# A change to a kernel

A Trainium2 kernel in raw Bass. Each change is traced through the code before it is run; then its result is given, and at the end why.

## The inputs

From the reference program:

~~~python
D_MODEL = 1024
BATCH = 1
SEQ = 512
DEPTH = 1
N_META = 16
BLOCK = 128
META_PAD = BLOCK - N_META
RET_HEADS = 4
RET_DK = D_MODEL // 8
RET_DV = D_MODEL // 4
DIFF_HEADS = 8
DIFF_HD = D_MODEL // 16
DIFF_VD = 2 * DIFF_HD
CONV_WIDTH = D_MODEL
CONV_K = 3
N_BRANCH = 3
BRANCH_W = D_MODEL
D_FF = 4 * D_MODEL
EPS = 1e-6
NEG_INF = -1e30
IN_WIDTHS = (RET_HEADS * RET_DK, RET_HEADS * RET_DK, RET_HEADS * RET_DV, RET_HEADS * RET_DV,
             2 * DIFF_HEADS * DIFF_HD, 2 * DIFF_HEADS * DIFF_HD, DIFF_HEADS * DIFF_VD,
             CONV_WIDTH, CONV_WIDTH, CONV_WIDTH, N_BRANCH * D_MODEL)
D_IN = sum(IN_WIDTHS)
GRID_W = 64
CTX_LEN = 256
N_HEADS_NA = 8
HEAD_DIM_NA = 64
WIN_H = 8
WIN_W = 16
NA_QCOLS = 16
NA_KCOLS = 32
N_HEADS_MLA = 8
MLA_Q_RANK = 768
MLA_KV_RANK = 256
MLA_NOPE_DIM = 64
MLA_ROPE_DIM = 32
MLA_V_DIM = 64
D_FF_2 = 2816
ROPE_BASE = 10000.0
RMS_EPS = 1e-6
ATTN_QBLOCK = 128
N_MOD = 9
HALF_STEP = 0.5
NA_WIDTH = N_HEADS_NA * HEAD_DIM_NA
def setup_inputs(seed=0):
    out = dict(first_inputs(seed))
    for name, value in second_inputs(seed + 1).items():
        if name != "x":
            out[name + "_2"] = value
    return out
def setup_inputs(seed=0):
    import zlib
    import numpy as np
    out = dict(_drawn_inputs(seed))
    spreads = {}
    factors = {'diff_subln_w': 7.076,
     'norm2_w': 3.551,
     'final_norm_w': 2.859,
     'norm_g_2': 5.271,
     'b_gate_2': 5.153,
     'g_q_lora_2': 8.0,
     'g_kv_lora_2': 8.0,
     'rpb_2': 8.0}
    for name, (base, spread) in spreads.items():
        noise = np.random.default_rng([zlib.crc32(name.encode()), seed]).standard_normal(out[name].shape)
        drawn = base * np.exp(spread * noise) if base else spread * noise
        out[name] = jnp.asarray(drawn.astype(out[name].dtype))
    for name, factor in factors.items():
        out[name] = (out[name] * factor).astype(out[name].dtype)
    return out
~~~

## The kernel

This version passes the check below. Parts that the changes do not touch are left out, as marked.

~~~python
import math
from contextlib import ExitStack
import numpy as np
import concourse.bass as bass
from concourse import mybir
F32 = mybir.dt.float32
F32R = mybir.dt.float32r
ALU = mybir.AluOpType
ACT = mybir.ActivationFunctionType
AX = mybir.AxisListType.X
P = 128
D = 1024
KC = D // P
SEQ = 512
META = 16
T1 = META + SEQ
CTX = 256
T2 = CTX + SEQ
NT = SEQ // P
EPS = 1e-6
NEG = -1e30
TILES = [(0, META)] + [(META + P * t, P) for t in range(NT)]
RET_H, RET_DK, RET_DV = 4, P, 2 * P
# ... lines 24 to 42 left out
    at = 0
# ... lines 44 to 86 left out
class Count:
    def __init__(self, base, *terms):
        self.base, self.terms = base, terms
    def __add__(self, n):
        return Count(self.base + n, *self.terms)
    @property
    def slot(self):
        return self.base % 2
    def value(self, add=0):
        v = self.base + add
        for reg, step in self.terms:
            v = reg * step + v
        return v
    def turns(self):
        return Count(self.base // 2, *((reg, step // 2) for reg, step in self.terms))
# ... lines 102 to 106 left out
def flat(ap, n):
    names = " ".join(f"d{i}" for i in range(len(ap.shape)))
    return ap.rearrange(f"{names} -> ({names})").rearrange("(r n) -> r n", n=n)
def val(count):
    return count.value() if isinstance(count, Count) else count
# ... lines 112 to 139 left out
G1 = [(0, T1 // 2), (T1 // 2, T1 // 2)]
# ... lines 141 to 143 left out
GM = [(META, SEQ)]
def build(nc, I, out):
    with ExitStack() as ctx:
        def sem(name):
            return ctx.enter_context(nc.semaphore(name))
# ... lines 149 to 151 left out
        def at(name, off, shape, dt=F32):
            return nc.alloc_sbuf_tensor_at(name, [P] + list(shape), dt, offset=base0 + off)
        top = [0]
        def seq(name, shape, dt=F32):
            n = 4 * int(np.prod(shape))
            t = at(name, top[0], shape, dt)
            top[0] += (n + 31) // 32 * 32
            return t
        raw = [seq(f"raw{s}", [KC, P]) for s in range(2)]
        wh = [seq(f"w_hi{s}", [KC, P], F32R) for s in range(2)]
        wl = [seq(f"w_lo{s}", [KC, P], F32R) for s in range(2)]
        const = seq("const", [CONST_N])
        col_a = seq("col_a", [65])
        col_b = seq("col_b", [72])
        col_c = seq("col_c", [72])
        silu_c = seq("silu_c", [KC, 2])
        ada = seq("ada", [72, 2])
# ... lines 169 to 174 stand in the diff
            a, n = _C[name]
            return const[lo:hi, a:a + n]
        ident = cst("ident")
        ones = cst("ones")
        eps_col = cst("eps")
        minus_half = cst("minus_half")
        ACT_B = KC * T1 * 4
        X = at("x1", PH, [KC, T1])
        HH = at("h_hi", PH + ACT_B, [KC, T1], F32R)
        HL = at("h_lo", PH + 2 * ACT_B, [KC, T1], F32R)
        BH = at("branch_hi", PH + 3 * ACT_B, [KC, SEQ], F32R)
        BL = at("branch_lo", PH + 4 * ACT_B, [KC, SEQ], F32R)
        MG = at("merged", PH + 5 * ACT_B, [KC, SEQ])
        SCR = PH + 6 * ACT_B
        tmp = [at(f"tmp{s}", SCR + s * 4 * T1, [T1]) for s in range(2)]
        sqb = [at(f"square{s}", SCR + (2 + s) * 4 * T1, [T1]) for s in range(2)]
        ssq = at("ssq", SCR + 4 * 4 * T1, [T1])
        rstd = at("rstd", SCR + 5 * 4 * T1, [T1])
# ... lines 193 to 199 left out
        ST_W = [T1 - max(q0, META) for q0, _ in TILES]
        ST_AT = [sum(ST_W[:c]) for c in range(5)]
        QT = list(enumerate(TILES))[1:]
# ... lines 203 to 232 left out
        cc = at("conv_c", S1 + 4 * T1, [T1])
        cu = at("conv_u", S1 + 8 * T1, [T1])
        cy = at("conv_y", S1 + 12 * T1, [SEQ])
        sg = at("gate", S1 + 4 * 4 * T1, [SEQ])
# ... lines 237 to 242 stand in the diff
        lam_v = at("lam_v", PH + 3 * ACT_B + 4096 * 5 + 1536, [4, 64])
        lam_p = at("lam_p", PH + 3 * ACT_B + 4096 * 5 + 2560, [2, 64])
        AD = max(SCR_USED + 4 * T1, S1 + 6 * 4 * T1 + 2 * ACT_B)
        araw = [at(f"ada_raw{s}", AD + s * 4096, [2, ADA_W]) for s in range(2)]
# ... lines 247 to 250 left out
        H2H = at("h2_hi", PH + XM, [KC, SEQ], F32R)
        H2L = at("h2_lo", PH + 2 * XM, [KC, SEQ], F32R)
        Y2 = at("y2", PH, [KC, SEQ])
        U2 = PH + 3 * XM
        X2 = at("x2", U2 + 114432, [KC, SEQ])
        UL2 = at("u2_lo", PH + 3 * ACT_B, [KC, SEQ], F32R)
        UH2 = at("u2_hi", PH + 3 * ACT_B + XM, [KC, SEQ], F32R)
# ... lines 258 to 263 left out
        ctxr = [at(f"ctx_rows{t}", PH + 5 * ACT_B + 4096 * t, [D]) for t in range(2)]
        YC = at("ctx_y", PH + 5 * ACT_B, [KC, CTX])
        HCH = at("ctx_h_hi", PH + 5 * ACT_B + XC, [KC, CTX], F32R)
        HCL = at("ctx_h_lo", TOP, [KC, CTX], F32R)
        XCT = at("ctx_x", S1, [KC, CTX])
        UCH = at("ctx_u_hi", PH + 3 * ACT_B, [KC, CTX], F32R)
        UCL = at("ctx_u_lo", PH + 3 * ACT_B + XC, [KC, CTX], F32R)
# ... lines 271 to 273 left out
        wl += [at(f"w_lo{2 + s}", PH + 3 * ACT_B + XM + 4096 * s, [KC, P], F32R) for s in range(2)]
# ... lines 275 to 326 left out
        NG = [at(f"na_merged{s}", PH + s * XC, [KC, CTX]) for s in range(2)]
        orow = [at(f"out_rows{s}", U2 + s * 4096, [D]) for s in range(2)]
        G = [ps(f"unit_acc{s}", 1024) for s in range(2)]
        A = [ps(f"aux{s}", 1024) for s in range(2)]
        raw_landed = [sem(f"raw_landed{s}") for s in range(4)]
        hi_split = sem("hi_split")
        lo_split = sem("lo_split")
        unit_done = sem("unit_done")
        evicted = [sem(f"evicted{s}") for s in range(2)]
# ... lines 336 to 349 stand in the diff
        lam_dve = sem("lam_dve")
        lam_act = sem("lam_act")
        nrm_sq = sem("nrm_sq")
        nrm_add = sem("nrm_add")
        nrm_sum = sem("nrm_sum")
        nrm_root = sem("nrm_root")
        ap_tmp = sem("ap_tmp")
        ap_hi = sem("ap_hi")
        ap_lo = sem("ap_lo")
# ... lines 359 to 392 left out
                return t[lo:rows, 0:n]
            return t[:, :].rearrange("p (s n) -> p s n", s=2)[lo:rows, :, 0:n]
        def like(ap, geo):
            return ap if len(geo) == 1 else two(ap, geo[0][1])
# ... lines 397 to 402 stand in the diff
        def ctx_slot(v):
            return (v.base - U_CX) % 4
        def ctx_kc(r):
            return 6 if r >= 60 else KC
        def ctx_landed(eng, v):
# ... lines 408 to 433 stand in the diff
                if u.terms:
                    alone(sp, sp_passed)
                sp.dma_start(raw[u.slot][:, 0:kc, 0:n], src.rearrange("(k p) n -> p k n", p=P)).then_inc(
                    raw_landed[u.slot], 16)
            def load_ada(q, group, piece):
                sp.wait_ge(ada_used, val(q + 1))
                if q.terms:
                    alone(sp, sp_passed)
                r = piece % 4 * 2 * P
                sp.dma_start(araw[q.slot][:, :, :],
                             I["w_ada_2"][0, r:r + 2 * P, bass.ds(val(group) * ADA_W, ADA_W)].rearrange(
                                 "(k p) n -> p k n", p=P)).then_inc(ada_landed[q.slot], 16)
            def cols(name, at_, n=P, j=None, r0=0, rn=D):
                w = I[name][0] if j is None else I[name][0, j]
                return w[r0:r0 + rn, bass.ds(at_, n)]
            def ret_cols(h, k):
                c, step = ((W_RQ, P), (W_RK, P), (W_RV, 256), (W_RV + P, 256), (W_RG, 256), (W_RG + P, 256))[k]
# ... lines 451 to 456 stand in the diff
            with sp.Fori(0, RET_H - 1) as h:
                for k in range(2, 6):
                    load(Count(U_RET + k, (h, 6)), ret_cols(h, k), KC, P)
                for k in range(2):
# ... lines 461 to 463 left out
            def load_branch(r):
                with sp.Fori(0, 2) as i:
# ... lines 466 to 471 left out
            with sp.Fori(0, DIFF_H // 2) as i:
                for e in range(2):
                    for k, c in enumerate((W_DQ, W_DK, W_DV)):
                        load(Count(U_DIFF + 3 * e + k, (i, 6)), cols("w_in", i * 256 + (c + e * P)), KC, P)
            load_branch(1)
            with sp.Fori(0, 2) as i:
                for e in range(4):
                    for k, c in enumerate((W_CB, W_CC, W_CX)):
# ... lines 480 to 484 left out
            for t in range(2):
                sp.dma_start(ctxr[t][:, :], I["ctx_2"][0, P * t:P * (t + 1), :]).then_inc(ctx_in, 16)
# ... lines 487 to 506 left out
            def ctx_load(u, src, kc):
                if u.terms or u.base - U_CX >= 4:
                    sp.wait_ge(lo_split, val(u + (-3)))
                elif u.base - U_CX < 2:
                    sp.wait_ge(lo_split, val(u + (-1)))
# ... lines 512 to 514 left out
                sp.dma_start(raw[s][:, 0:kc, :], src.rearrange("(k p) n -> p k n", p=P)).then_inc(raw_landed[s], 16)
# ... lines 516 to 552 left out
            def load_rpb():
                src = I["rpb_2"][0]
# ... lines 555 to 592 left out
            for t in range(NT):
                sp.wait_ge(o_cp, t + 1)
                sp.dma_start(grid[16 * t:16 * t + 16, :, :], orow[t % 2][:, :]).then_inc(o_st[t % 2], 16)
            for s in range(2):
                sp.wait_ge(o_st[s], 32)
        @block.tensor
        def _(pe):
            def tr(dst, src, k=P, k0=0):
                return pe.transpose(dst, src, ident[k0:k0 + k, k0:k0 + k])
            def unit(u, hi, lo, geo, kc=KC, n=P, ready=None, part=None, ws=None):
                w_hi, w_lo = (wh[u.slot], wl[u.slot]) if ws is None else (wh[ws], wl[ws])
                k0, k1 = part or (0, kc)
                if k0 == 0:
                    pe.wait_ge(lo_split, val(u + 1))
                    pe.wait_ge(evicted[u.slot], val(u.turns() + 1))
                s = u.slot
                for k in range(k0, k1):
                    if ready is not None:
                        pe.wait_ge(ready[0], ready[1] + k + 1)
                    for i, (w, x) in enumerate(((w_hi, hi), (w_hi, lo), (w_lo, hi))):
                        for j, (a, m) in enumerate(geo):
                            last = pe.matmul(G[s][0:n, 512 * j:512 * j + m], w[:, k, 0:n], x[:, k, a:a + m],
                                             start=(k == 0 and i == 0), stop=(k == kc - 1 and i == 2))
                if k1 == kc:
                    last.then_inc(unit_done, 1)
            norms = [0]
            def sum_squares(src, geo):
                norms[0] += 1
                pe.wait_ge(nrm_add, NSQ[norms[0]])
                for j, (a, m) in enumerate(geo):
# ... lines 623 to 642 stand in the diff
                for k in (1, 2):
                    unit(u + k, HH, HL, G1)
                for s in range(2):
                    pe.wait_ge(evicted[s], val(u.turns() + 2))
                for c, (q0, n) in enumerate(TILES):
                    if c >= 2:
                        pe.wait_ge(r_st, val(Count(c - 1, (h, 5))))
                    w = ST_W[c]
                    pe.matmul(A[c % 2][0:n, 0:w], rk[:, q0:q0 + n], rq[:, SEQ - w:SEQ],
                              start=True, stop=True).then_inc(r_sc, 1)
                unit(u + 3, HH, HL, G1)
# ... lines 654 to 656 left out
                for half in range(2):
                    for t, (q0, n) in reversed(list(enumerate(TILES))):
                        a = (t - 1) * RET_DV + half * P
                        dst = A[1][0:n, half * P:half * P + P] if t == 0 else A[0][:, a:a + P]
                        last = tr(dst, rvT[half][:, q0:q0 + n])
                last.then_inc(r_vt, 1)
                unit(u + 4, HH, HL, GM)
                pe.wait_ge(r_v, val(Count(1, (h, 1))))
                for t, (q0, n) in reversed(QT):
                    dst = A[0][:, (t - 1) * RET_DV:t * RET_DV]
                    for c in range(t, -1, -1):
                        k0, kn = TILES[c]
                        a = ST_AT[c] + q0 - max(k0, META)
                        last = pe.matmul(dst, rST[0:kn, a:a + n], rV[0:kn, c, :], start=(c == t), stop=(c == 0))
                last.then_inc(r_pv, 1)
                unit(u + 5, HH, HL, GM)
                pe.wait_ge(r_y, val(Count(1, (h, 1))))
                for half in range(2):
                    for t, (q0, n) in reversed(QT):
                        a = P * (t - 1)
                        last = tr(A[half][:, a:a + n], rY[:, t - 1, half * P:half * P + P])
# ... lines 678 to 700 left out
            def diff_head(i, e, more):
# ... lines 702 to 708 left out
                def qk(t):
                    q0, n = TILES[t]
# ... lines 711 to 724 left out
                def transpose_p(t):
                    q0, n = TILES[t]
# ... lines 727 to 733 left out
                    tr(meta_pT(t, n), p[0:n, 0:META], n).then_inc(d_tr, 1)
                def pv(t):
                    q0, n = TILES[t]
# ... lines 737 to 751 left out
                for t, (q0, n) in reversed(list(enumerate(TILES))):
                    dst = A[1][0:n, P:2 * P] if t == 0 else A[1][:, 512 + P * (t - 1):512 + P * t]
# ... lines 754 to 1098 left out
        def _(act):
            for s in range(2):
                act.sem_inc(evicted[s], 1)
            def split(v, kc=KC, back=1):
                act.drain()
                landed(act, v)
                if v.terms or v.base >= 2:
                    act.wait_ge(unit_done, val(v + (-back)))
                act.activation(wh[v.slot][:, 0:kc, :], raw[v.slot][:, 0:kc, :], ACT.Copy).then_inc(hi_split, 1)
# ... lines 1108 to 1110 left out
            nsq, nroot, nap = [0], [0], [0]
            def square(chunk, buf, n):
                if nsq[0] >= 2:
                    act.wait_ge(nrm_add, val(nsq[0] - 1))
                act.activation(buf[nsq[0] % 2][:, 0:n], chunk, ACT.Square).then_inc(nrm_sq, 1)
                nsq[0] += 1
            def square_in_turn(chunk, buf, n, i, e):
                act.wait_ge(nrm_add, val(turn(i, nsq[0] - 1 + e, 2)))
                alone(act, act_passed)
                act.activation(buf[(nsq[0] + e) % 2][:, 0:n].unsqueeze(1), chunk, ACT.Square).then_inc(nrm_sq, 1)
            def root(dst, geo, features):
                nroot[0] += 1
                act.drain()
                act.wait_ge(nrm_sum, nroot[0])
                n0 = geo[0][0]
                n1 = geo[-1][0] + geo[-1][1]
                v = dst[:, n0:n1]
                act.activation(like(v, geo), acc(A[0], geo), ACT.Ln, bias=eps_col, scale=1.0 / features)
                act.drain()
                act.activation(v, v, ACT.Exp, scale=-0.5).then_inc(nrm_root, 1)
            def hi_part(dst, src):
# ... lines 1132 to 1150 stand in the diff
                    done(u + k)
                    geo = G1 if k else GM
                    act.activation(like(dst[:, :], geo), acc(G[k % 2], geo), ACT.Copy).then_inc(evicted[k % 2], 1)
                    split(u + k + 2)
                act.wait_ge(r_vt, val(Count(1, (h, 1))))
                act.activation(rV[:, 1:5, :], A[0][:, :].rearrange("p (t n) -> p t n", t=4), ACT.Copy)
                act.activation(rV[0:META, 0, :], A[1][0:META, 0:RET_DV], ACT.Copy).then_inc(r_v, 1)
                for k in (4, 5):
                    done(u + k)
                    act.activation(rg[k - 4][:, :], acc(G[k % 2], GM), ACT.Silu).then_inc(evicted[k % 2], 1)
                    split(u + k + 2)
                for half in range(2):
                    act.wait_ge(r_tmp, val(Count(half + 1, (h, 2))))
                    act.activation(BH[:, bass.ds(h * 2 + half, 1), :], tmp[half][:, 0:SEQ].unsqueeze(1),
                                   ACT.Copy).then_inc(r_hi, 1)
            def merge(r):
                with act.Fori(0, KC) as n:
# ... lines 1168 to 1170 left out
                    act.activation(sg[:, :], acc(G[u.slot], GM), ACT.Sigmoid).then_inc(evicted[u.slot], 1)
                    split(u + 2)
                    split(u + 3)
                    if r == 2:
                        act.wait_ge(mg_add, val(Count(1, (n, 1))))
                        act.activation(MH[:, bass.ds(n, 1), :], MG[:, bass.ds(n, 1), :], ACT.Copy).then_inc(mg_hi, 1)
            merge(0)
            def diff_project(u, k, e):
                v = u + k
                done(v)
                geo = G1 if k else GM
                act.activation(like((dqs[e], dks[e], dvT)[k][:, :], geo), acc(G[v.slot], geo),
                               ACT.Copy).then_inc(evicted[v.slot], 1)
                split(v + 2)
            def diff_head(i, e, more):
# ... lines 1186 to 1191 left out
                def exps(t):
                    q0, n = TILES[t]
                    act.drain()
                    act.wait_ge(d_log, val(cnt(5 - t)))
                    for m in range(2):
                        p = dL[t % 2][m][0:n, 0:q0 + n]
                        last = act.activation(p, p, ACT.Exp, bias=dnb[0:n, t % 2, m:m + 1], scale=0.125,
                                              accum_out=dsum[0:n, t % 2, m:m + 1])
                    last.then_inc(d_exp, 1)
                def copy_pT(t):
                    q0, n = TILES[t]
# ... lines 1203 to 1205 left out
                    act.activation(dT[t % 2][:, 1:t + 1, :],
                                   A[1][:, 512:512 + P * t].rearrange("p (c n) -> p c n", n=P),
                                   ACT.Copy).then_inc(d_at, 1)
                def out_o(t):
                    q0, n = TILES[t]
# ... lines 1211 to 1213 left out
                    act.activation(dsq[:, :], A[1][:, 256:384], ACT.Square,
                                   accum_out=dss[:, t - 1:t]).then_inc(d_o, 1)
                head = i * 2 + e
                act.drain()
                act.activation(dR[:, :], rel[:, :], ACT.Copy,
                               scale=cst("slope8")[:, bass.ds(head, 1)]).then_inc(d_bias, 1)
# ... lines 1220 to 1223 left out
                act.activation(dV[:, 1:5, :], A[1][:, 512:1024].rearrange("p (c n) -> p c n", n=P),
                               ACT.Copy).then_inc(d_v, 1)
# ... lines 1226 to 1239 left out
                act.activation(BH[:, bass.ds(head, 1), :], A[0][:, 0:SEQ].unsqueeze(1), ACT.Copy,
                               scale=small[:, 0:1]).then_inc(d_hi, 1)
# ... lines 1242 to 1251 left out
            with act.Fori(0, KC // 2) as i:
                for e in range(2):
                    u = Count(U_CONV + 3 * e, (i, 6))
                    for k, dst in enumerate((cb, cc)):
# ... lines 1256 to 1258 left out
                        act.activation(like(dst[:, :], geo), acc(G[s], geo), ACT.Copy).then_inc(evicted[s], 1)
# ... lines 1260 to 1262 left out
                    act.activation(BH[:, bass.ds(i * 2 + e, 1), :], cy[:, :].unsqueeze(1), ACT.Copy).then_inc(c_hi, 1)
# ... lines 1264 to 1272 left out
            def ff_up(part):
                with act.Fori(0, 4) as i:
                    for e in range(2):
                        u = count(U_FF + e, (part, 16), (i, 2))
                        done(u)
                        act.activation(sqb[0][:, 0:SEQ], acc(G[u.slot], GM), ACT.Relu).then_inc(ff_r, 1)
                        split(u + 2)
                        act.wait_ge(evicted[u.slot], val(u.turns() + 2))
                        act.activation(BH[:, bass.ds(i * 2 + e, 1), :], sqb[1][:, 0:SEQ].unsqueeze(1),
                                       ACT.Copy).then_inc(ff_hi, 1)
# ... lines 1283 to 1287 left out
            for n in range(KC):
                u = Count(U_FF + 16 * (FF1 // D - 1) + n)
                done(u)
                act.activation(sqb[0][:, 0:SEQ], acc(G[u.slot], GM), ACT.Relu).then_inc(ff_r, 1)
                split(u + 2)
                act.wait_ge(evicted[u.slot], val(u.turns() + 2))
                act.activation(BH[:, n, :], sqb[1][:, 0:SEQ], ACT.Copy).then_inc(ff_hi, 1)
# ... lines 1295 to 1301 left out
            def modulate_chunk(i, shift, e, c, t, hi):
                act.wait_ge(ap_tmp, nap[0] + 1)
# ... lines 1304 to 1314 left out
            def ctx_split(v):
# ... lines 1316 to 1320 left out
                act.activation(wh[s][:, 0:kc, :], raw[s][:, 0:kc, :], ACT.Copy).then_inc(hi_split, 1)
# ... lines 1322 to 1326 left out
            def ctx_up(u, n):
                done(u)
                act.activation(tmc[0][:, :], acc(G[u.slot], GC), ACT.Silu).then_inc(evicted[u.slot], 1)
# ... lines 1330 to 1332 left out
                act.activation(UCH[:, n, :], tmc[1][:, :], ACT.Copy).then_inc(ff_hi, 1)
# ... lines 1334 to 1357 left out
            def squares2(src, ready):
                act.drain()
                act.wait_ge(ap_lo, nap[0])
# ... lines 1361 to 1363 left out
            def swiglu(base, f0, final, chores=None):
                def up(u, n):
                    done(u)
                    act.activation(tm2[0][:, 0:SEQ], acc(G[u.slot], GS), ACT.Silu).then_inc(
# ... lines 1368 to 1371 left out
                    act.activation(UH2[:, bass.ds(n, 1), :], tm2[1][:, 0:SEQ].unsqueeze(1),
                                   ACT.Copy).then_inc(ff_hi, 1)
                act.wait_ge(ap_lo, nap[0])
# ... lines 1375 to 1409 left out
            def na_ctx(k):
# ... lines 1411 to 1413 left out
                dst = kct[:, k, :] if k < 4 else vct[:, k - 4, :] if k < 8 else ckvc[:, k - 8, :] if k < 10 \
                    else mkr[0:QK, 0:CTX]
                act.activation(dst, acc(G[v.slot], GC, rows), ACT.Copy).then_inc(evicted[v.slot], 1)
# ... lines 1417 to 1432 left out
            def na_project(u, k, p):
                v = u + k
                dst = (nqs[p], nks[p], nvT)[k]
                done(v)
                act.activation(dst[:, 0:SEQ], acc(G[v.slot], GS), ACT.Copy).then_inc(evicted[v.slot], 1)
                split(v + 2)
            def low_rank_project(k):
                v = Count(U_LORA + k)
                done(v)
                if k < 2:
                    act.activation(ckvT[:, k, CTX:T2], acc(G[v.slot], GS), ACT.Copy).then_inc(evicted[v.slot], 1)
                    act.activation(ckvT[:, k, 0:CTX], ckvc[:, k, :], ACT.Copy)
                else:
                    act.activation(mkr[0:QK, CTX:T2], acc(G[v.slot], GS, QK), ACT.Copy).then_inc(evicted[v.slot], 1)
                    act.drain().then_inc(k_kr, 1)
                split(v + 2)
            def na_pair(i, p, last_pair):
# ... lines 1450 to 1454 left out
                for s in range(8):
# ... lines 1456 to 1458 left out
                    act.activation(nP[b][:, 0:256], nP[b][:, 0:256], ACT.Exp, bias=nst[:, b, 3:4], scale=0.125,
                                   accum_out=nst[:, b, 4:5])
                    act.activation(nP[b][:, 256:512], A[0][:, 512 * b + 256:512 * b + 512], ACT.Exp,
                                   bias=nst[:, b, 3:4], scale=0.125, accum_out=nst[:, b, 5:6]).then_inc(n_exp, 1)
# ... lines 1463 to 1470 left out
            for c in range(4):
                act.wait_ge(n_ot, c + 1)
                act.activation(NA_OH[:, c, :], A[c % 2][:, 0:SEQ], ACT.Copy).then_inc(n_hi, 1)
# ... lines 1474 to 1481 left out
            for k in range(6):
                u = Count(U_LORA + 3 + k)
                done(u)
                act.activation(cqT[:, k, :], acc(G[u.slot], GS), ACT.Copy).then_inc(evicted[u.slot], 1)
                split(u + 2)
                if k == 0:
                    act.wait_ge(ap_lo, nap[0])
# ... lines 1489 to 1492 left out
            def mla_q(u, e, kc):
                done(u)
                act.activation(mqs[e][0:QK, :], acc(G[u.slot], GS, QK), ACT.Copy).then_inc(evicted[u.slot], 1)
                split(u + 2, kc)
            def mla_kv(u, e, kc):
# ... lines 1498 to 1500 left out
                act.activation(two(mvT[:, :], T2 // 2)[NOPE:P], acc(G[s], G2, P, NOPE), ACT.Copy).then_inc(evicted[s], 1)
                split(u + 2, kc)
            def mla_head(i, e, more):
# ... lines 1504 to 1506 left out
                def exps(t):
# ... lines 1508 to 1510 left out
                    act.activation(mP[b][:, :], A[0][:, 0:T2], ACT.Exp, bias=mst[:, b, 1:2], scale=QK ** -0.5,
                                   accum_out=mst[:, b, 2:3]).then_inc(k_exp, 1)
                exps(0)
                for t in range(NT):
# ... lines 1515 to 1517 left out
                    act.activation(mT[t % 2][:, 0:4, :], A[1][:, 0:512].rearrange("p (c n) -> p c n", n=P),
                                   ACT.Copy).then_inc(k_at, 1)
# ... lines 1520 to 1527 left out
                act.activation(sgn[:, :], acc(G[una.slot], GS), ACT.Sigmoid,
                               bias=col_b[:, bass.ds(i * 2 + (48 + e), 1)]).then_inc(evicted[una.slot], 1)
# ... lines 1530 to 1538 left out
            for c in range(4):
                act.wait_ge(k_ot, c + 1)
                act.activation(ML_OH[:, c, :], A[c % 2][:, 0:SEQ], ACT.Copy).then_inc(k_hi, 1)
            def mla_merge(u, n, kc):
                split(u + 2)
                done(u)
                act.activation(sgl[:, :], acc(G[u.slot], GS), ACT.Sigmoid,
                               bias=col_b[:, bass.ds(n + (48 + KC), 1)]).then_inc(evicted[u.slot], 1)
                split(u + 3, kc)
                act.wait_ge(mg_add, val(turn(n, KC + 1, 1)))
                act.activation(MH2[:, bass.ds(n, 1), :], tm2[0][:, 0:SEQ].unsqueeze(1), ACT.Copy).then_inc(mg_hi, 1)
# ... lines 1550 to 1552 left out
            with act.Fori(0, 4) as i:
                for e in range(2):
                    u = Count(U_OUT2 + e, (i, 2))
                    done(u)
                    act.activation(Y2[:, bass.ds(i * 2 + e, 1), :], acc(G[u.slot], GS).unsqueeze(1),
                                   ACT.Copy).then_inc(evicted[u.slot], 1)
# ... lines 1559 to 1562 left out
            root(rs2, GS, D)
            squares2(X2, lambda c: act.wait_ge(x2_out, 2 * KC + c + 1))
            root(rs2, GS, D)
# ... lines 1566 to 1568 left out
            root(rs2, GS, D)
        @block.gpsimd
        def _(pool):
            pool.wait_ge(const_in, 16)
# ... lines 1573 to 1577 left out
                pool.tensor_tensor(dpow[:, :], dss2[:, :], minus_half[:, 0:NT], ALU.pow).then_inc(d_pow, 1)
            pool.wait_ge(ctx_out, KC)
            pool.memset(YC[:, :, :], 0.0).then_inc(y_zero, 1)
            pool.wait_ge(x2_out, KC)
            pool.memset(Y2[:, :, :], 0.0).then_inc(y_zero, 1)
            pool.memset(rpbT[:, :, :], 0.0).then_inc(rpb_zero, 1)
            for c in range(KC):
                pool.drain()
                pool.wait_ge(nrm_sq, 8 * KC + c + 1)
                if c == 0:
                    pool.tensor_copy(ss2[:, 0:SEQ], tm2[0][:, 0:SEQ]).then_inc(nrm_add, 1)
                else:
                    pool.tensor_tensor(ss2[:, 0:SEQ], ss2[:, 0:SEQ], tm2[c % 2][:, 0:SEQ], ALU.add).then_inc(nrm_add, 1)
            pool.wait_ge(n_tab, 1)
            for e in range(2):
                pool.tensor_copy(nBs[e][:, :, :], nB[:, :, e, :]).then_inc(n_bias, 1)
            with pool.Fori(0, NA_H // 2 - 1) as p:
# ... lines 1595 to 1601 left out
        def _(dve):
            def split(v, kc=KC):
                dve.wait_ge(hi_split, val(v + 1))
                s = v.slot
                dve.tensor_tensor(wl[s][:, 0:kc, :], raw[s][:, 0:kc, :], wh[s][:, 0:kc, :].bitcast(F32),
                                  ALU.subtract).then_inc(lo_split, 1)
# ... lines 1608 to 1610 left out
            nsq, nroot, nap = [0], [0], [0]
            def add_square(dst, buf, n, first):
                b = buf[nsq[0] % 2][:, 0:n]
                nsq[0] += 1
                dve.drain()
                dve.wait_ge(nrm_sq, nsq[0])
                if first:
                    dve.tensor_copy(dst, b).then_inc(nrm_add, 1)
                else:
                    dve.tensor_tensor(dst, dst, b, ALU.add).then_inc(nrm_add, 1)
            def add_in_turn(dst, buf, n, i, e):
                dve.drain()
                dve.wait_ge(nrm_sq, val(turn(i, nsq[0] + 1 + e, 2)))
                dve.tensor_tensor(dst, dst, buf[(nsq[0] + e) % 2][:, 0:n], ALU.add).then_inc(nrm_add, 1)
            def rooted():
                nroot[0] += 1
                dve.drain()
                dve.wait_ge(nrm_root, nroot[0])
            def scaled(chunks, bufs, hi, lo, scale):
                n0 = nap[0]
                def low(c):
                    dve.wait_ge(ap_hi, n0 + c + 1)
                    dve.tensor_tensor(lo(c), bufs(c), hi(c).bitcast(F32), ALU.subtract).then_inc(ap_lo, 1)
                for c in range(chunks):
                    if c >= 2:
                        dve.drain()
                    scale(c, bufs(c)).then_inc(ap_tmp, 1)
                    if c >= 1:
                        low(c - 1)
                low(chunks - 1)
                nap[0] += chunks
                dve.drain()
# ... lines 1643 to 1652 stand in the diff
            dve.tensor_reduce(small[:, 2:4], lam_p[:, :, :], AX, ALU.add).then_inc(lam_dve, 1)
            dve.tensor_scalar(small[:, 0:1], col_a[:, 48:49], 1.0 - LAM_INIT, None, ALU.mult)
# ... lines 1655 to 1673 stand in the diff
                split(u + 2)
                split(u + 3)
                for c, (q0, n) in enumerate(TILES):
                    dve.wait_ge(r_sc, val(Count(c + 1, (h, 5))))
                    w = ST_W[c]
                    d0 = max(q0, META) - q0
# ... lines 1680 to 1697 left out
                for t, _ in QT:
                    last = dve.tensor_scalar(rY[:, t - 1, :], head_psum(t), bag[:, t - 1, 0:1], rpow[:, t - 1:t],
                                             ALU.subtract, ALU.mult)
# ... lines 1701 to 1704 left out
                for half in range(2):
                    dve.tensor_tensor(tmp[half][:, 0:SEQ], A[half][:, 0:SEQ], rg[half][:, :],
                                      ALU.mult).then_inc(r_tmp, 1)
                dve.drain()
                for half in range(2):
                    dve.wait_ge(r_hi, val(Count(half + 1, (h, 2))))
                    dve.tensor_tensor(BL[:, bass.ds(h * 2 + half, 1), :], tmp[half][:, 0:SEQ].unsqueeze(1),
                                      BH[:, bass.ds(h * 2 + half, 1), :].bitcast(F32), ALU.subtract).then_inc(br_lo, 1)
# ... lines 1713 to 1744 left out
            def merge_chunk(r, n, h, e, u):
# ... lines 1746 to 1753 left out
                else:
                    dve.tensor_tensor(tmp[0][:, 0:SEQ], acc(G[s], GS), sg[:, :], ALU.mult).then_inc(evicted[s], 1)
# ... lines 1756 to 1760 left out
                if r == 2:
                    dve.drain()
                    dve.wait_ge(mg_hi, n + 1)
                    dve.tensor_tensor(ML[:, n:n + 1, :], mg, MH[:, n:n + 1, :].bitcast(F32),
                                      ALU.subtract).then_inc(m_lo, 1)
# ... lines 1766 to 1768 left out
            def diff_head(i, e, more):
# ... lines 1770 to 1772 left out
                def logits(t):
                    q0, n = TILES[t]
# ... lines 1775 to 1795 left out
                def combine(t):
                    q0, n = TILES[t]
# ... lines 1798 to 1807 left out
                    dve.scalar_tensor_tensor(out=p0, in0=p0, scalar=drc[0:n, b, 0:1], in1=p1, op0=ALU.mult,
                                             op1=ALU.subtract).then_inc(d_att, 1)
# ... lines 1810 to 1825 left out
                dve.scalar_tensor_tensor(out=BL[:, c, :], in0=A[0][:, 0:SEQ].unsqueeze(1), scalar=small[:, 0:1],
                                         in1=BH[:, c, :].bitcast(F32), op0=ALU.mult,
                                         op1=ALU.subtract).then_inc(br_lo, 1)
# ... lines 1829 to 1839 left out
            for h in range(2):
                for e in range(4):
# ... lines 1842 to 1865 left out
                    dve.tensor_tensor(BL[:, c, :], cy[:, :].unsqueeze(1), BH[:, c, :].bitcast(F32),
                                      ALU.subtract).then_inc(br_lo, 1)
# ... lines 1868 to 1870 left out
            for n in range(KC):
# ... lines 1872 to 1874 left out
                dve.tensor_tensor(x, acc(G[u.slot], GS), x, ALU.add).then_inc(evicted[u.slot], 1)
# ... lines 1876 to 1883 left out
            def ff_up(part, final):
                for n in range(KC):
# ... lines 1886 to 1894 left out
                    dve.tensor_tensor(BL[:, n, :], sqb[1][:, 0:SEQ], BH[:, n, :].bitcast(F32),
                                      ALU.subtract).then_inc(ff_lo, 1)
# ... lines 1897 to 1921 left out
            def scale_part(c, t, x, r):
                dve.drain()
                dve.tensor_tensor(t, x[:, c, :], r, ALU.mult).then_inc(ap_tmp, 1)
            def low_part(c, t, hi, lo):
                nap[0] += 1
                dve.wait_ge(ap_hi, nap[0])
                dve.tensor_tensor(lo[:, c, :], t, hi[:, c, :].bitcast(F32), ALU.subtract).then_inc(ap_lo, 1)
            def ff_down(part, final):
                for n in range(KC):
# ... lines 1931 to 1933 left out
                    dve.tensor_tensor(x, acc(G[u.slot], GS), x, ALU.add).then_inc(evicted[u.slot], 1)
# ... lines 1935 to 1956 left out
            def ctx_split(v):
                r, s, kc = v.base - U_CX, ctx_slot(v), ctx_kc(v.base - U_CX)
                dve.wait_ge(hi_split, val(v + 1))
                dve.tensor_tensor(wl[s][:, 0:kc, :], raw[s][:, 0:kc, :], wh[s][:, 0:kc, :].bitcast(F32),
                                  ALU.subtract).then_inc(lo_split, 1)
# ... lines 1962 to 1966 left out
            def ctx_up(u, n, f):
# ... lines 1968 to 1971 left out
                dve.tensor_tensor(tmc[1][:, :], acc(G[s], GC), tmc[0][:, :], ALU.mult).then_inc(evicted[s], 1)
# ... lines 1973 to 1975 left out
                dve.tensor_tensor(UCL[:, n, :], tmc[1][:, :], UCH[:, n, :].bitcast(F32), ALU.subtract).then_inc(ff_lo, 1)
            def ctx_down(u, n, final):
                for e in range(2):
# ... lines 1979 to 1981 left out
                    dve.tensor_tensor(y, acc(G[v.slot], GC), y, ALU.add).then_inc(evicted[v.slot], 1)
# ... lines 1983 to 2026 left out
            def swiglu(base, f0, final, chores=None):
                def up(u, n, fcount):
# ... lines 2029 to 2032 left out
                    dve.tensor_tensor(tm2[1][:, 0:SEQ], acc(G[s], GS), tm2[0][:, 0:SEQ], ALU.mult).then_inc(evicted[s], 1)
# ... lines 2034 to 2037 left out
                    dve.tensor_tensor(UL2[:, c, :], tm2[1][:, 0:SEQ].unsqueeze(1), UH2[:, c, :].bitcast(F32),
                                      ALU.subtract).then_inc(ff_lo, 1)
                def down(u, n, last):
                    done(u)
                    y = Y2[:, bass.ds(n, 1), :]
                    dve.tensor_tensor(y, acc(G[u.slot], GS).unsqueeze(1), y, ALU.add).then_inc(evicted[u.slot], 1)
# ... lines 2044 to 2182 left out
            for c in range(4):
                dve.wait_ge(n_hi, c + 1)
                dve.tensor_tensor(NA_OL[:, c, :], A[c % 2][:, 0:SEQ], NA_OH[:, c, :].bitcast(F32),
                                  ALU.subtract).then_inc(n_lo, 1)
# ... lines 2187 to 2273 left out
            for c in range(4):
                dve.wait_ge(k_hi, c + 1)
                dve.tensor_tensor(ML_OL[:, c, :], A[c % 2][:, 0:SEQ], ML_OH[:, c, :].bitcast(F32),
                                  ALU.subtract).then_inc(k_lo, 1)
            def mla_merge(u, n, kc):
# ... lines 2279 to 2282 left out
                dve.tensor_tensor(tm2[1][:, 0:SEQ], acc(G[s], GS), sgl[:, :], ALU.mult).then_inc(evicted[s], 1)
# ... lines 2284 to 2292 left out
                dve.tensor_tensor(ML2[:, c, :], tm2[0][:, 0:SEQ].unsqueeze(1), MH2[:, c, :].bitcast(F32),
                                  ALU.subtract).then_inc(m_lo, 1)
# ... lines 2295 to 2337 left out
~~~

## The check

Each version is built for the chip and then run in the instruction-level simulator with its race detector on. The run must end, and the outputs must be finite and agree with the reference within bounds. A version can fail by a data race, a semaphore race, a deadlock, NaN or inf, wrong values, a read of memory that it has not written, or a refusal by the build. The simulator fills memory that was never written with NaN and refuses most reads of bytes that still belong to an earlier tile.

## Change 1, to the kernel above

~~~diff
--- before.py
+++ after.py
@@ -169,6 +169,8 @@
         gain = [seq(f"gain{i}", [KC, 2]) for i in range(3)]
         resg = [seq(f"res_gain{i}", [KC, 2]) for i in range(3)]
         small = seq("small", [8])
+        row_sum = seq("row_sum", [8])
+        row_rstd = seq("row_rstd", [8])
         rope = seq("rope", [2, SEQ])
         PH = top[0]
         def cst(name, lo=0, hi=P):
@@ -237,6 +239,7 @@
         MH = at("merged_hi", S1 + 6 * 4 * T1, [KC, SEQ], F32R)
         ML = at("merged_lo", S1 + 6 * 4 * T1 + ACT_B, [KC, SEQ], F32R)
         xt = [at(f"x_rows{t}", PH + 3 * ACT_B + 4096 * t, [D]) for t in range(5)]
+        row_sq_to = at("row_squares", PH + 5 * ACT_B, [D])
         rows_a = at("rows_a", PH + 3 * ACT_B + 4096 * 5, [P])
         rows_b = at("rows_b", PH + 3 * ACT_B + 4096 * 5 + 512, [P])
         rows_c = at("rows_c", PH + 3 * ACT_B + 4096 * 5 + 1024, [P])
@@ -336,14 +339,20 @@
         const_in = sem("const_in")
         pe_passed, act_passed = sem("pe_passed"), sem("act_passed")
         sp_passed, dve_passed = sem("sp_passed"), sem("dve_passed")
-        x_in = sem("x_in")
+        x_in = [sem(f"x_in{t}") for t in range(5)]
         rows_in = sem("rows_in")
+        rows_more_in = sem("rows_more_in")
+        row_sq = sem("row_sq")
+        row_std = sem("row_std")
+        row_rec = sem("row_rec")
+        row_up = sem("row_up")
+        cols_more = sem("cols_more")
+        x_kept = sem("x_kept")
         decay_in = sem("decay_in")
         rel_in = sem("rel_in")
         rope_in = sem("rope_in")
         lam_in = sem("lam_in")
         xT_done = sem("xT_done")
-        xT_out = sem("xT_out")
         cols_done = sem("cols_done")
         cols_out = sem("cols_out")
         cols_act = sem("cols_act")
@@ -397,6 +406,7 @@
         def meta_pT(t, n):
             a = P if t == 4 else 512 + P * t
             return A[1][0:META, a:a + n]
+        XT0 = P - META
         def landed(eng, v):
             loads = v.base // 2 - (CX // 4 if v.base >= U_FA else 0)
             eng.wait_ge(raw_landed[v.slot], val(Count(16 * loads + 16, *((r, 8 * st) for r, st in v.terms))))
@@ -408,26 +418,20 @@
             s, turns = ctx_slot(v), (v.base - U_CX) // 4
             eng.wait_ge(raw_landed[s], 16 * (turns + 1 + (U_CX // 2 if s < 2 else 0)))
         NSQ = {}
-        for k, chunks in enumerate((8, 8, 8, 8, 8, 8, 8, 8, 8, 2, 6, 8, 8, 8)):
+        for k, chunks in enumerate((8, 8, 8, 8, 8, 8, 8, 8, 2, 6, 8, 8, 8)):
             NSQ[k + 1] = NSQ.get(k, 0) + chunks
         block = ctx.enter_context(nc.Block())
         @block.sync
         def _(sp):
             sp.dma_start(const[:, :], I["const"]).then_inc(const_in, 16)
-            for t, (q0, n) in enumerate(TILES):
-                src = I["meta_tokens"] if t == 0 else I["x"][0, P * (t - 1):P * t, :]
-                sp.dma_start(xt[t][0:n, :], src).then_inc(x_in, 16)
             row = 0
             for src, n in ((I["norm1_w"], 8), (I["norm2_w"], 8), (I["final_norm_w"], 8), (I["conv_w"], 24),
                            (I["diff_subln_w"], 1), (I["c_2"], 8), (I["c_ctx_2"], 8)):
                 sp.dma_start(rows_a[row:row + n, :], flat(src, P)).then_inc(rows_in, 16)
                 row += n
-            row = 0
-            for src, n in ((I["norm_g_2"], 48), (I["b_gate_2"], 16), (I["g_q_lora_2"], 6), (I["g_kv_lora_2"], 2)):
-                sp.dma_start(rows_b[row:row + n, :], flat(src, P)).then_inc(rows_in, 16)
-                row += n
-            sp.dma_start(rows_c[0:72, :], flat(I["b_ada_2"], P)).then_inc(rows_in, 16)
-            sp.dma_start(lam_v[:, :, :], I["diff_lambda"].partition_broadcast(P)).then_inc(lam_in, 16)
+            for t, (q0, n) in enumerate(TILES):
+                src = I["meta_tokens"] if t == 0 else I["x"][0, P * (t - 1):P * t, :]
+                sp.dma_start(xt[t][0:n, :], src).then_inc(x_in[t], 16)
             def load(u, src, kc, n):
                 if u.terms or u.base >= 2:
                     sp.wait_ge(lo_split, val(u + (-1)))
@@ -451,6 +455,12 @@
                 return cols("w_in", h * step + c)
             for k in range(2):
                 load(Count(k), ret_cols(0, k), KC, P)
+            row = 0
+            for src, n in ((I["norm_g_2"], 48), (I["b_gate_2"], 16), (I["g_q_lora_2"], 6), (I["g_kv_lora_2"], 2)):
+                sp.dma_start(rows_b[row:row + n, :], flat(src, P)).then_inc(rows_more_in, 16)
+                row += n
+            sp.dma_start(rows_c[0:72, :], flat(I["b_ada_2"], P)).then_inc(rows_more_in, 16)
+            sp.dma_start(lam_v[:, :, :], I["diff_lambda"].partition_broadcast(P)).then_inc(lam_in, 16)
             sp.dma_start(DT[:, :, :], I["decay"]).then_inc(decay_in, 16)
             sp.dma_start(rel[:, :], I["rel"]).then_inc(rel_in, 16)
             sp.dma_start(rope[NOPE:QK, :, :], I["rope"]).then_inc(rope_in, 16)
@@ -623,20 +633,27 @@
                     last = pe.matmul(A[0][:, 512 * j:512 * j + m], ones, src[:, a:a + m], start=True, stop=True)
                 last.then_inc(nrm_sum, 1)
             pe.wait_ge(const_in, 16)
-            pe.wait_ge(rows_in, 16 * 12)
-            tr(A[0][:, 0:65], rows_a[0:65, :], 65)
-            tr(A[0][:, 128:200], rows_b[0:72, :], 72)
-            tr(A[0][:, 256:328], rows_c[0:72, :], 72).then_inc(cols_done, 1)
-            pe.wait_ge(x_in, 16 * 5)
-            pe.wait_ge(cols_out, 1)
-            for c in range(KC):
+            pe.wait_ge(rows_in, 16 * 7)
+            tr(A[1][:, 640:705], rows_a[0:65, :], 65).then_inc(cols_done, 1)
+            def x_chunk(c):
                 if c >= 2:
-                    pe.wait_ge(xT_out, val(c - 1))
+                    pe.wait_ge(x_kept, c - 1)
                 for t, (q0, n) in enumerate(TILES):
-                    dst = A[c % 2][:, 512:512 + n] if t == 0 else A[c % 2][:, P * (t - 1):P * t]
-                    last = tr(dst, xt[t][0:n, P * c:P * (c + 1)], n)
+                    if c == 0:
+                        pe.wait_ge(x_in[t], 16)
+                    last = tr(A[c % 2][:, XT0 + q0:XT0 + q0 + n], xt[t][0:n, P * c:P * (c + 1)], n)
                 last.then_inc(xT_done, 1)
-            sum_squares(ssq, G1)
+            for c in range(2):
+                x_chunk(c)
+            pe.wait_ge(row_rec, 1)
+            for t, (q0, n) in enumerate(TILES):
+                last = tr(G[1][:, XT0 + q0:XT0 + q0 + n], row_rstd[0:n, t:t + 1].to_broadcast([n, P]), n)
+            last.then_inc(row_up, 1)
+            for c in range(2, KC):
+                x_chunk(c)
+            pe.wait_ge(rows_more_in, 16 * 5)
+            tr(A[1][:, 768:840], rows_b[0:72, :], 72)
+            tr(A[1][:, 896:968], rows_c[0:72, :], 72).then_inc(cols_more, 1)
             def retention(h):
                 u = Count(U_RET, (h, 6))
                 unit(u, HH, HL, GM, ready=(ap_lo, 0))
@@ -1132,19 +1149,28 @@
                 nap[0] += 1
                 act.wait_ge(ap_tmp, nap[0])
                 act.activation(dst, src, ACT.Copy).then_inc(ap_hi, 1)
+            act.wait_ge(const_in, 16)
+            act.wait_ge(row_sq, 1)
+            for t, (q0, n) in enumerate(TILES):
+                act.drain()
+                act.wait_ge(x_in[t], 16)
+                act.activation(row_sq_to[0:n, :], xt[t][0:n, :], ACT.Square, accum_out=row_sum[0:n, t:t + 1])
+            act.drain()
+            act.activation(row_sum[:, 0:5], row_sum[:, 0:5], ACT.Sqrt, bias=eps_col, scale=1.0 / D).then_inc(row_std, 1)
+            split(Count(0))
+            for c in range(KC):
+                act.wait_ge(xT_done, c + 1)
+                act.activation(X[:, c, :], A[c % 2][:, XT0:XT0 + T1], ACT.Copy).then_inc(x_kept, 1)
+                if c:
+                    hi_part(HH[:, c - 1, :], tmp[(c - 1) % 2][:, :])
+                if c == 3:
+                    split(Count(1))
+            hi_part(HH[:, KC - 1, :], tmp[(KC - 1) % 2][:, :])
             act.wait_ge(cols_out, 1)
             c2 = col_a[:, 49:65].rearrange("p (e k) -> p k e", e=2)
             act.activation(silu_c[:, :, :], c2, ACT.Silu).then_inc(cols_act, 1)
             act.wait_ge(lam_dve, 1)
             act.activation(small[:, 4:6], small[:, 2:4], ACT.Exp).then_inc(lam_act, 1)
-            for v in range(2):
-                split(Count(v))
-            for c in range(KC):
-                act.wait_ge(xT_out, c + 1)
-                square(X[:, c, :], sqb, T1)
-            root(rstd, G1, D)
-            for c in range(KC):
-                hi_part(HH[:, c, :], tmp[c % 2][:, :])
             with act.Fori(0, RET_H) as h:
                 u = Count(U_RET, (h, 6))
                 for k, dst in enumerate((rq, rk, rvT[0], rvT[1])):
@@ -1643,10 +1669,30 @@
             dve.memset(ada[:, :, 1], 0.0)
             dve.sem_inc(ada_used, 2)
             dve.sem_inc(ada_out, 1)
+            dve.memset(row_sum[:, :], 1.0).then_inc(row_sq, 1)
             dve.wait_ge(cols_done, 1)
-            dve.tensor_copy(col_a[:, :], A[0][:, 0:65])
-            dve.tensor_copy(col_b[:, :], A[0][:, 128:200])
-            dve.tensor_copy(col_c[:, :], A[0][:, 256:328]).then_inc(cols_out, 1)
+            dve.tensor_copy(col_a[:, :], A[1][:, 640:705]).then_inc(cols_out, 1)
+            dve.wait_ge(row_std, 1)
+            dve.reciprocal(row_rstd[:, 0:5], row_sum[:, 0:5]).then_inc(row_rec, 1)
+            split(Count(0))
+            dve.wait_ge(row_up, 1)
+            def x_low(c):
+                nap[0] += 1
+                dve.wait_ge(ap_hi, nap[0])
+                dve.tensor_tensor(HL[:, c, :], tmp[c % 2][:, :], HH[:, c, :].bitcast(F32), ALU.subtract).then_inc(ap_lo, 1)
+            for c in range(KC):
+                dve.wait_ge(x_kept, c + 1)
+                dve.drain()
+                dve.scalar_tensor_tensor(out=tmp[c % 2][:, :], in0=X[:, c, :], scalar=col_a[:, c:c + 1],
+                                         in1=G[1][:, XT0:XT0 + T1], op0=ALU.mult, op1=ALU.mult).then_inc(ap_tmp, 1)
+                if c:
+                    x_low(c - 1)
+                if c == 4:
+                    split(Count(1))
+            x_low(KC - 1)
+            dve.wait_ge(cols_more, 1)
+            dve.tensor_copy(col_b[:, :], A[1][:, 768:840])
+            dve.tensor_copy(col_c[:, :], A[1][:, 896:968])
             dve.wait_ge(lam_in, 16)
             dve.tensor_tensor(lam_p[:, :, :], lam_v[:, 0:4:2, :], lam_v[:, 1:4:2, :], ALU.mult)
             dve.drain()
@@ -1655,19 +1701,7 @@
             dve.wait_ge(lam_act, 1)
             dve.scalar_tensor_tensor(out=small[:, 1:2], in0=small[:, 4:5], scalar=LAM_INIT, in1=small[:, 5:6],
                                      op0=ALU.add, op1=ALU.subtract)
-            for v in range(2):
-                split(Count(v))
-            for c in range(KC):
-                dve.wait_ge(xT_done, c + 1)
-                dve.tensor_copy(X[:, c, META:T1], A[c % 2][:, 0:SEQ])
-                dve.tensor_copy(X[:, c, 0:META], A[c % 2][:, SEQ:T1]).then_inc(xT_out, 1)
-                if c >= 1:
-                    add_square(ssq[:, :], sqb, T1, c == 1)
-            add_square(ssq[:, :], sqb, T1, False)
-            rooted()
-            scaled(KC, lambda c: tmp[c % 2][:, :], lambda c: HH[:, c, :], lambda c: HL[:, c, :],
-                   lambda c, b: dve.scalar_tensor_tensor(out=b, in0=X[:, c, :], scalar=col_a[:, c:c + 1],
-                                                         in1=rstd[:, :], op0=ALU.mult, op1=ALU.mult))
+            dve.drain()
             dve.wait_ge(decay_in, 16)
             with dve.Fori(0, RET_H) as h:
                 u = Count(U_RET, (h, 6))
~~~

### Trace

**1. Hunks in order.**
- SBUF: `row_sum` and `row_rstd` (8 floats each) are added before `PH`. `row_sq_to` is added at `PH + 5*ACT_B`, which is also the start of `merged`.
- Semaphores: `x_in` becomes five. New ones are `rows_more_in`, `row_sq`, `row_std`, `row_rec`, `row_up`, `cols_more` and `x_kept`. `xT_out` goes.
- `XT0 = 112`. The `NSQ` list loses one 8.
- SP: the row loads are reordered and split 7 and 5.
- PE: `rows_a` goes to `A[1][640:705]`, x chunks go to `A[c%2][112:640]`, the rstd broadcast goes to `G[1]`, and rows_b/c go to `A[1]` 768 and 896. The first `sum_squares` is removed.
- ACT: row squares with `accum_out`, a Sqrt, x copies and hi parts. Eight `square` calls and one `root` are removed.
- DVE: memset, reciprocal, scale and low parts. Eight `add_square` calls, one `rooted` and one `scaled` are removed. A drain is added before the head loop.

**2. SP counts.** `rows_in` gets 7 DMAs and PE waits for 112. `rows_more_in` gets 4+1 = 5 and PE waits for 80. Each `x_in[t]` gets 16, and both PE and ACT wait for 16. Every wait is for the full total of its semaphore, so completion order among the DMAs does not matter.

**3. Transpose geometry.** For t=0 the columns are 112..128, for t=1 128..256, for t=3 384..512 and for t=4 512..640. No transpose crosses the bank edge at 512. ACT reads 112..640, which is 528 columns = T1, meta first. That matches `X[:, c, :]`.

**4. Row statistics.** Could `row_sum` be read unwritten on partitions 16..127 of column 0? `dve.memset(row_sum[:, :], 1.0).then_inc(row_sq, 1)` fills it, and ACT waits for `row_sq`. ACT then writes columns 0..4, drains and takes Sqrt(sum/1024 + eps), with `const_in` already waited for. DVE takes the reciprocal after `row_std`, and PE waits for `row_rec`. Transposing `[n, 128]` with step 0 gives `[128, n]`, each column holding its own row's rstd. The value is right and the operands are SBUF in, PSUM out.

**5. Chunk pipeline by hand.**
- c=0: PE fills A[0], ACT copies and `x_kept`=1, DVE scales into tmp[0] and `ap_tmp`=1.
- c=1: ACT copies and `x_kept`=2, then `hi_part(0)` waits `ap_tmp` 1 and `ap_hi`=1. DVE scales 1, then `x_low(0)` waits `ap_hi` 1.
- c=2: PE waits `x_kept` 1. DVE rewrites tmp[0] after `ap_hi` 1 (ACT's read is done) and a drain.
- c=4: DVE's `split(Count(1))` needs `hi_split` 2, which ACT issues at its c=3.
- c=7: ACT's final `hi_part(7)` needs `ap_tmp` 8, and `x_low(7)` needs `ap_hi` 8.

No cycle appears here. `col_a` as a pointer scalar was written by DVE instructions earlier, with drains between.

**6. G[1] reuse.** Could unit 1 overwrite rstd while DVE still reads it? PE must first pass unit 0 with `ready=(ap_lo, 0)`, whose k=7 waits `ap_lo` 8. That increment is on `x_low(7)`, after the last scale on DVE's in-order queue. The line `pe.wait_ge(ready[0], ready[1] + k + 1)` protects G[1].

**7. PSUM banks of A[1].** The old `pe.wait_ge(cols_out, 1)` is gone. Nothing orders `x_chunk(1)`'s t=4 write (512..640) after DVE's read of 640..705, both in the tensor's second bank. At the end, PE writes 768..840 and 896..968 of that bank after chunk 7, with no wait for `x_kept` 8, while ACT may be reading 512..640. The bytes are disjoint. The Trainium skill's PSUM page says different engines on one bank and quadrant collide even at disjoint columns. This is a real hazard on hardware; whether the checker reports disjoint columns is not shown by the printed lines.

**8. Other memory.** `row_sq_to` lies over `merged`, whose first use is in the later merge. rows_a to rows_c and lam_v begin at `PH + 3*ACT_B + 20480`, which is 3584 bytes into the branch_lo region, and end before `5*ACT_B` = branch_lo + 16896. `row_sq_to` therefore does not touch them. Lines 193 to 199 are left out, so other placements cannot be checked.

**9. Who else counts the removed norm?** Removing it takes 8 increments off each of `nrm_sq` and `nrm_add`, and one off each of `nrm_sum` and `nrm_root`. The ACT and DVE counters `nsq` and `nroot` and PE's `norms` are local and start at 0, so they shift by themselves. `NSQ` drops an 8. Pool, however, has an absolute constant that no hunk changes: `pool.wait_ge(nrm_sq, 8 * KC + c + 1)`, i.e. 65..72.

**10. Which norm is Pool's?** In the old list of chunks, eight norms of 8 precede the ninth, so its squares raise `nrm_sq` to 65..72. That agrees with Pool's constant exactly. The norm has KC chunks, so it cannot be the tenth (2) or eleventh (6). In the new list `(8, 8, 8, 8, 8, 8, 8, 8, 2, 6, 8, 8, 8)` the same norm is the eighth, after 56 squares, and produces 57..64.

**11. Run it.** At Pool's norm `nrm_sq` = 56 and `nrm_add` = 56. ACT can issue squares 57 and 58. The next square has a local count of 58 and must wait for `nrm_add` >= 57, by the two-buffer rule printed in `square`. Pool alone supplies that add, and at c=0 it waits for `nrm_sq` 65. Even if ACT issued all eight squares, `nrm_sq` would be 64. A 65th square belongs to the following norm, behind `root`, which needs `nrm_sum`. PE gives that only after `pe.wait_ge(nrm_add, NSQ[norms[0]])` with NSQ[8] = 64. The adds 57..64 are Pool's. So Pool waits for ACT, ACT for PE or Pool, and PE for Pool.

**12. Does an unseen increment rescue it?** The old total already matched 65 with the removed squares included, and no hunk adds an `nrm_sq` increment. The new count is eight short, whatever the omitted lines contain.

**13. Weighing.** The stalled Pool wait is met on every schedule. The shared bank in A[1] is met earlier, but with disjoint columns its detection is less certain. The row statistics, chunk pipeline and G[1] reuse look sound. The forecast is a hang at Pool's square accumulation in the second block, with a reported PSUM bank conflict as the alternative.

Verdict before the run: it deadlocks (chance of passing: 3 in 100).

### Result

The version failed with a data race.

~~~text
PsumBankConflict: PSUM bank conflict (core 0): PE WRITE(aux1) and the earlier DVE READ(aux1) both use PSUM bank 7, partitions 0-31, and nothing orders them: the earlier instruction is DVE instruction #3 and engine PE is only synchronized with DVE instructions through #0.
Prior Instruction I-14939 : DVE TensorCopy wait:S[cols_done]>=1 out=[dt.float32@col_a_56_set:[[65, 128], [1, 65]]] in=[dt.float32@aux1_set+640:[[1024, 128], [1, 65]]]  update:S[cols_out]++1
Current Instruction I-2091 :  PE Matmult out=[dt.float32@aux1_set+512:[[1024, 128], [1, 128]]] in=[dt.float32@const_55_set:[[481, 128], [1, 128]], dt.float32@x_rows4_133_set+128:[[1024, 128], [1, 128]]] start_tensor_calc=True stop_tensor_calc=True is_transpose=True tile_size=(128, 128) tile_position=(0, 0)  update:S[xT_done]++1
~~~

## Trying a fix

Step 7 found it: PE's I-2091 writes chunk 1's `aux1+512` in bank 7; DVE's I-14939 reads `aux1+640`. PE needs `cols_out` 1 before chunk 1, and `x_kept` 8 before `rows_b`. Steps 9 to 11's Pool count becomes `7 * KC`, keeping both engines' overlap.

~~~diff
--- before.py
+++ after.py
@@ -644,6 +644,7 @@
                     last = tr(A[c % 2][:, XT0 + q0:XT0 + q0 + n], xt[t][0:n, P * c:P * (c + 1)], n)
                 last.then_inc(xT_done, 1)
-            for c in range(2):
-                x_chunk(c)
+            x_chunk(0)
+            pe.wait_ge(cols_out, 1)
+            x_chunk(1)
             pe.wait_ge(row_rec, 1)
             for t, (q0, n) in enumerate(TILES):
@@ -653,4 +654,5 @@
                 x_chunk(c)
             pe.wait_ge(rows_more_in, 16 * 5)
+            pe.wait_ge(x_kept, KC)
             tr(A[1][:, 768:840], rows_b[0:72, :], 72)
             tr(A[1][:, 896:968], rows_c[0:72, :], 72).then_inc(cols_more, 1)
@@ -1610,5 +1612,5 @@
             for c in range(KC):
                 pool.drain()
-                pool.wait_ge(nrm_sq, 8 * KC + c + 1)
+                pool.wait_ge(nrm_sq, 7 * KC + c + 1)
                 if c == 0:
                     pool.tensor_copy(ss2[:, 0:SEQ], tm2[0][:, 0:SEQ]).then_inc(nrm_add, 1)
~~~

The DVE copy behind `cols_out` needs only `cols_done`, and ACT reaches `x_kept` 8 without `rows_b` or `rows_c`, so neither new wait closes a cycle. Pool's waits become 57 to 64, the eighth norm's squares. The remaining risk is a left-out line that relied on the removed first norm, such as another absolute count or a `square_in_turn` starting at zero. A pass is likely. Chance of passing: 77 in 100.

The patched version passed the check.

The pass confirms that the three edits together satisfy the check; the `x_kept` and Pool edits were not tested alone, and the patched version was not run on a chip. The patch cures the reported pair by order, with the row statistics kept. The phrase "keeping both engines' overlap" is too broad: chunk 1's transposes now wait for DVE's copy, and those of `rows_b` and `rows_c` for ACT's last copy.

## Why change 1 failed

The deciding rule, on the PSUM page of the Trainium skill and in the message, is that two engines on one bank and quadrant must be ordered even at disjoint columns. Before the change, `pe.wait_ge(cols_out, 1)` stood ahead of all the x transposes and gave that order. The guard `if c >= 2` in `x_chunk` does not replace it.

A run on a chip could go wrong: the page gives `PSUM_COLLISION` and mostly wrong reads on overlap. Whether the two overlap in time was not run.

The trace in hindsight. Step 7 found the exact pair: "Nothing orders `x_chunk(1)`'s t=4 write (512..640) after DVE's read of 640..705". Step 13 then ranked it below the hang because "with disjoint columns its detection is less certain". That left open whether byte overlap is required, although step 7 had just cited the bank and quadrant rule.

Under that rule the printed order settled the ranking. The pair sits in PE's first chunks, and the missing wait leaves it unordered on every schedule, while Pool's wait comes after 56 squares. Later x chunks were safe from this copy: PE passes `pe.wait_ge(row_rec, 1)`, whose increment follows the copy on DVE's queue.

The second fault, Pool's stale `8 * KC + c + 1`, is supported by the count of steps 9 to 11, and the patched version has `7 * KC + c + 1`; the hang itself was not run. The tail hazard of step 7 is closed there by `pe.wait_ge(x_kept, KC)`; that pair was not reported either.

To carry over. When a wait is removed or a small PSUM scratch is moved, list each engine's accesses by bank and quadrant rather than by column, and check that every cross-engine pair on one bank and quadrant is ordered by semaphores, directly or through other engines. Rank an unordered pair at the start of the program above a later hang.
